# A change to a kernel

A Trainium2 kernel in raw Bass. Each change is traced through the code before it is run; then its result is given, and at the end why.

## The inputs

From the reference program:

~~~python
D_MODEL = 2048
BATCH = 1
SEQ = 256
DEPTH = 1
DEC_BATCH = 8
DEC_SEQ = 8
PAST_LEN = 2048
PAGE_SIZE = 128
MIX_WIDTH = D_MODEL
POOL_WIDTH = MIX_WIDTH // 2
POOL_WINDOWS = (2, 4, 8, 16)
POOL_GROUP = POOL_WIDTH // len(POOL_WINDOWS)
POOL_BUF = max(POOL_WINDOWS) - 1
RWKV_WIDTH = MIX_WIDTH - POOL_WIDTH
HEAD_DIM = 64
N_HEADS = RWKV_WIDTH // HEAD_DIM
DECAY_LORA = 64
AAA_LORA = 64
GATE_LORA = 160
SHIFT_WIDTH = 3 * RWKV_WIDTH + DECAY_LORA + AAA_LORA + GATE_LORA
PROJ_WIDTH = POOL_WIDTH + SHIFT_WIDTH
LNX_EPS = 64e-5
RMS_EPS = 1e-6
N_EXPERTS = 16
N_EXPERT_GROUPS = 4
EXPERTS_PER_GROUP = N_EXPERTS // N_EXPERT_GROUPS
TOP_K = 2
GROUP_SCORE_K = 2
D_EXPERT = D_MODEL // 2
MOE_BLOCK = 128
kernel_name = "hybrid_pool_rwkv7_moe_adaln_step"
~~~

The reference program's inputs, by name, type and shape:

~~~text
x_prompt: float32 [1, 256, 2048]
x_sample: float32 [8, 8, 2048]
state_wkv: float32 [1, 8, 16, 64, 64]
state_pool: float32 [1, 8, 15, 1024]
state_shift: float32 [1, 8, 3360]
c_prompt: float32 [1, 2048]
c_sample: float32 [8, 2048]
w_ada: float32 [1, 2048, 12288]
b_ada: float32 [1, 12288]
norm1_g: float32 [1, 2048]
norm2_g: float32 [1, 2048]
w_in: float32 [1, 2048, 4384]
w_pool: float32 [1, 4, 256, 256]
pool_scale: float32 [1, 1024]
mu_shift: float32 [1, 3360]
w0: float32 [1, 1024]
w2: float32 [1, 64, 1024]
a0: float32 [1, 1024]
a2: float32 [1, 64, 1024]
g2: float32 [1, 160, 1024]
k_k: float32 [1, 1024]
k_a: float32 [1, 1024]
r_k: float32 [1, 1024]
lnx_w: float32 [1, 1024]
lnx_b: float32 [1, 1024]
w_out: float32 [1, 2048, 2048]
w_router: float32 [2048, 16]
b_router: float32 [16]
w_gate: float32 [1, 16, 2048, 1024]
w_up: float32 [1, 16, 2048, 1024]
w_down: float32 [1, 16, 1024, 2048]
final_g: float32 [2048]
~~~

## The kernel

This version passes the check below. Parts that the changes do not touch are left out, as marked.

~~~python
from contextlib import ExitStack
import concourse.bass as bass
from concourse import mybir
from concourse.alu_op_type import AluOpType as ALU
ACT = mybir.ActivationFunctionType
AX = mybir.AxisListType
F32 = mybir.dt.float32
I32 = mybir.dt.int32
U32 = mybir.dt.uint32
P = 128
D = 2048
KT = D // P
# ... lines 13 to 24 left out
C = 64
# ... lines 26 to 30 left out
NE, NG, EPG = 16, 4, 4
FE = 1024
FT = FE // P
UNIT = 4096
SLOT = 64
MAXB = NE + (2 * T - 1) // SLOT
# ... lines 37 to 43 left out
def at(first, n=1):
    return slice(first, first + n) if isinstance(first, int) else bass.ds(first, n)
def earlier(eng, sem, turns, each=1):
    if not isinstance(turns, int) or turns > 0:
        eng.wait_ge(sem, turns * each)
class Order:
    def __init__(self, eng, sem, base=0):
        self.eng, self.sem, self.base, self.n = eng, sem, base, 0
    def did(self, ins):
        self.n += 1
        ins.then_inc(self.sem, 1)
        return ins
    def settle(self):
        self.eng.wait_ge(self.sem, self.base + self.n)
def clear(nc, sems):
    nums = sorted(s.num for s in sems)
    runs = []
# ... lines 61 to 70 left out
def build(nc, A, O):
    ctx = ExitStack()
    with ctx:
        def sb(name, shape, dt=F32, scope=None):
            return (scope or ctx).enter_context(nc.sbuf_tensor(name, shape, dt))
        own = {}
        def sem(name, scope=None):
            handle = (scope or ctx).enter_context(nc.semaphore(name))
            own.setdefault(id(scope), []).append(handle)
            return handle
        PS = ctx.enter_context(nc.psum_tensor("PS", [P, 8, 512], F32))
# ... lines 82 to 110 left out
        ld_w = [sem(f"ld_w{j}") for j in range(4)]
        ld_wide = [sem(f"ld_wide{j}") for j in range(3)]
        s_wo = [sem(f"s_wo{j}") for j in range(4)]
        w_out = A["w_out"][0].rearrange("(k p) n -> p k n", p=P)
        wx = ring[:, 0:2 * P * KT].rearrange("p (j k n) -> p j k n", j=2, k=KT)
        s_wx = [sem(f"s_wx{j}") for j in range(2)]
        x_early = ring[:, 2 * P * KT:2 * P * KT + 3 * T].rearrange("p (k t) -> p k t", k=3)
        s_xe = sem("s_xe")
        zrow = silT[:, :, :].rearrange("p k n -> p (k n)")[:, 0:27 * NC9].rearrange("p (j c) -> p j c", j=27)
        shift_out = sem("shift_out")
        past_pe, past_ve, past_pool = (sem(n) for n in "past_pe past_ve past_pool".split())
        phase_a(nc, A, O, sb, sem, prep, locals())
# ... lines 123 to 125 left out
        phase_b(nc, A, O, sb, sem, heads, locals())
        clear(nc, own[id(heads)])
        heads.close()
        phase_mix(nc, A, O, sb, sem, locals())
def phase_a(nc, A, O, sb, sem, sc, G):
    PS, ident, eps, PT, bT, adaT, silT = (G[k] for k in "PS ident eps PT bT adaT silT".split())
# ... lines 132 to 135 left out
    with ExitStack() as es:
# ... lines 137 to 148 left out
        t_raw, raw_ev, raw_out = (sem(n, sc) for n in "t_raw raw_ev raw_out".split())
        ld_x = [sem(f"ld_x{i}", sc) for i in range(3)]
        ld_c, ld_s, ld_p, ld_b, ld_pool = (sem(n, sc) for n in "ld_c ld_s ld_p ld_b ld_pool".split())
        ld_a = [sem(f"ld_a{j}", sc) for j in range(3)]
        hlo_ok, w1_done = (sem(n, sc) for n in "hlo_ok w1_done".split())
        id_ready, prow_zero, cs_ready = (sem(n, sc) for n in "id_ready prow_zero cs_ready".split())
        t_par, t_c, t_s, t_pool, t_x, x_evac, ada_mm, ada_used = (
            sem(n, sc) for n in "t_par t_c t_s t_pool t_x x_evac ada_mm ada_used".split())
        ada_copied, ada_red, par_ev, c_ev, sq_done, sqrt_done, xs_done, gp_seq, ve_seq, sil_a, x_evac2 = (
            sem(n, sc) for n in "ada_copied ada_red par_ev c_ev sq_done sqrt_done xs_done gp_seq ve_seq sil_a x_evac2".split())
        block = es.enter_context(nc.Block())
        @block.sync
        def _(sp):
            sp.dma_start(crow[0:1, :], A["c_prompt"]).then_inc(ld_c, 16)
            sp.dma_start(crow[1:NC9, :], A["c_sample"]).then_inc(ld_c, 16)
            def unit(n):
                c0 = GROUPS[n // 4] * P
                if n >= 3:
                    sp.wait_ge(ada_used, n - 2)
                sp.dma_start(part[n % 3], w_ada4[n % 4, :, :, c0:c0 + 1024]).then_inc(ld_a[n % 3], 16)
# ... lines 169 to 189 left out
        def _(act):
# ... lines 191 to 205 left out
            for i, (t0, n) in enumerate(TILES):
                nc.scalar.activation(ss2[0:n, i:i + 1], ss[0:n, i:i + 1], ACT.Sqrt, bias=eps[0:n, 0:1],
                                     scale=1.0 / D).then_inc(sqrt_done, 1)
            for k in range(0, KT, 2):
                act.wait_ge(t_x, k + 1)
                nc.scalar.copy(hT[:, k, :], PS[:, 4 + k % 4, 0:T]).then_inc(x_evac, 1)
# ... lines 212 to 230 left out
        def _(pe):
# ... lines 232 to 246 left out
            def unit(n):
                if n % 4 == 0 and n:
                    pe.wait_ge(ada_copied, n // 4)
                pe.wait_ge(ld_a[n % 3], 16 * (n // 3) + 16)
                for k in range(4):
                    kt = 4 * (n % 4) + k
                    for c in range(2):
                        g = 2 * c + k % 2
                        m = nc.tensor.matmul(PS[32 * g:32 * g + 32, 0, :], silT[:, kt, :],
                                             part[n % 3][:, k, 512 * c:512 * c + 512], start=(kt < 2),
                                             stop=(kt >= KT - 2), skip_group_check=True)
                m.then_inc(ada_used, 1)
# ... lines 259 to 399 left out
def modulate(nc, ve, o, hT, gs, sh, here=None, done=None, ks=range(0, KT, 4)):
# ... lines 401 to 422 left out
def phase_b(nc, A, O, sb, sem, sc, G):
    PS, ident, eps, PT, bT, adaT, silT, catT = (G[k] for k in "PS ident eps PT bT adaT silT catT".split())
# ... lines 425 to 430 left out
    with ExitStack() as es:
        t = lambda name, shape, dt=F32: sb(name, shape, dt, scope=sc)
        s = lambda names: [sem(n, None if n in ("ld_lora", "ld_sraw", "out_w", "out_p", "out_l", "out_m") else sc)
# ... lines 434 to 476 left out
        ld_a2 = [ld_a2, sem("ld_a3", sc)]
# ... lines 478 to 497 left out
        def states_out(eng, i, landed, rows=(0, 1)):
# ... lines 499 to 512 left out
        def masks(ve, o):
            ve.wait_ge(k_iota, 6)
            tt, ts = nc.vector.tensor_tensor, nc.vector.tensor_scalar
# ... lines 516 to 673 left out
        def _(pe):
# ... lines 675 to 683 left out
            def mixed(j, k, i, whole):
# ... lines 685 to 689 left out
                for r in (slice(0, P),) if whole else half:
                    nc.tensor.matmul(PS[r, j, 0:T], G["wo"][:, j, k, r], catT[:, k, :], start=(k == 0), stop=False,
                                     skip_group_check=True)
# ... lines 693 to 758 left out
            def pair(i, last):
# ... lines 760 to 767 left out
                def summed(bank, ones_, right):
                    for r in half:
                        m = nc.tensor.matmul(W[bank][r, 0:T], ones_[:, r], right[:, :], start=True, stop=True,
                                             skip_group_check=True)
# ... lines 772 to 814 left out
                def each(bank, left, right, start, stop, chunks=NCH):
                    for c in range(chunks):
                        for h, r in enumerate(half):
                            m = nc.tensor.matmul(W[bank][r, c * C:(c + 1) * C], left(c, h), right(c, h),
                                                 start=(start and c == 0), stop=(stop and c == chunks - 1),
                                                 skip_group_check=True)
# ... lines 821 to 849 left out
                for h, r in enumerate(half):
                    m = nc.tensor.matmul(W[2][r, 4 * C:5 * C], sgy[:, 1, :], ident[:, r], start=False, stop=False,
                                         skip_group_check=True)
                m.then_inc(t_g, 1)
                for h, r in enumerate(half):
                    nc.tensor.matmul(W[3][r, 4 * C:5 * C], ident[:, r], sgy[:, 0, :], start=True, stop=False,
                                     skip_group_check=True)
                ada(i, 1, 1)
                pe.wait_ge(bd_ok, 6 * i + 6)
                for c in range(4):
# ... lines 860 to 882 left out
                    for h, r in enumerate(half):
                        m = nc.tensor.matmul(W[1][r, 0:C], bkt[:, c, r], uv[:, c, r], start=True, stop=True,
                                             skip_group_check=True)
# ... lines 886 to 922 left out
            for k in range(KT - 1):
                nc.tensor.matmul(PS[:, 3, 0:T], G["wo"][:, 3, k, :], catT[:, k, :], start=(k == 0), stop=False,
                                 skip_group_check=True)
# ... lines 926 to 928 left out
        def _(act):
            act.wait_ge(k_zero, 1)
            for q in range(8):
# ... lines 932 to 943 left out
                nc.scalar.copy(plast[:, q % 2, :], bank[:, T - P:T]).then_inc(pool_in, 1)
                act.wait_ge(pool_in, q + 1)
                act.sem_inc(pre_ev, 1)
                if q == 5:
                    act.wait_ge(t_pt, 4)
                    nc.scalar.copy(ptok[:, :], PS[:, 3, :]).then_inc(ptok_ev, 1)
# ... lines 950 to 954 left out
            nc.scalar.copy(ptok[:, :], PS[:, 3, :]).then_inc(ptok_ev, 1)
# ... lines 956 to 961 left out
            def pair(i, last):
# ... lines 963 to 983 left out
                nc.scalar.copy(gg[:, :], W[3][:, 0:T]).then_inc(lev, 1)
# ... lines 985 to 1001 left out
                nc.scalar.copy(asum[:, :], PS[:, 3, :]).then_inc(a_cp, 1)
                act.wait_ge(t_tok, i + 1)
                nc.scalar.copy(bkt[:, :, :].rearrange("p c j -> p (c j)"), span(2, 5 * P)).then_inc(tok_ev, 1)
# ... lines 1005 to 1010 left out
                nc.scalar.copy(sgy[:, :, :].rearrange("p x t -> p (x t)"), W[3][:, 0:P]).then_inc(sg_ev, 1)
                for c in range(4):
                    now = slice(0, 5, 4) if c == 0 else slice(c, c + 1)
                    act.wait_ge(t_g, 4 * i + c + 1)
                    nc.scalar.copy(gs_[:, now, :], cut(W[2][:, 0:T])[:, now, :]).then_inc(g_ev, 1)
                    act.wait_ge(t_u, 4 * i + c + 1)
                    nc.scalar.copy(uv[half[1], now, half[1]], cut(W[0][:, 0:T])[half[1], now, :]).then_inc(u_ev2, 1)
                    if c == 1:
                        act.wait_ge(a_half, 4 * i + 4)
                        act.wait_ge(a_turn, 2 * i + 1)
                        nc.scalar.copy(asum[:, :], PS[:, 3, :]).then_inc(a_cp, 1)
                act.wait_ge(t_y, i + 1)
                nc.scalar.copy(yw[:, :], W[3][:, 0:T]).then_inc(yt_ev, 1)
# ... lines 1024 to 1029 left out
                nc.scalar.copy(pout[:, :], W[2][0:C, 0:P]).then_inc(so_ev, 1)
                nc.scalar.copy(sout[:, :, :].rearrange("p b j -> p (b j)"), W[1]).then_inc(so_ev, 1)
# ... lines 1032 to 1041 left out
        def _(ve):
# ... lines 1043 to 1086 left out
            def first(i, o):
# ... lines 1088 to 1090 left out
            first(0, o)
            o.settle()
            base = o.n
            def pair(i, last):
# ... lines 1095 to 1174 left out
                for n in range(1, LEVELS + 1):
# ... lines 1176 to 1186 left out
                    elif n == 3:
# ... lines 1188 to 1191 left out
                        if not last:
                            first(i + 1, o)
                nc.vector.scalar_tensor_tensor(out=rk[:, :], in0=zr[:, :], scalar=pc[:, K_RK:K_RK + 1], in1=k2[:, :],
                                               op0=ALU.mult, op1=ALU.mult).then_inc(rk_ok, 1)
                for c in range(4):
# ... lines 1197 to 1200 left out
                    end = lam[:, C * c + C - 1:C * c + C]
                    if c == 0:
                        nc.vector.tensor_scalar(st[:, :], W[1][:, 0:C], end, None, ALU.mult).then_inc(st_ok, 1)
                    else:
                        nc.vector.scalar_tensor_tensor(out=st[:, :], in0=W[1][:, 0:C], scalar=end, in1=stl[:, :],
# ... lines 1206 to 1248 left out
            with ve.Fori(1, PAIRS - 1) as i:
                pair(i, False)
            pair(PAIRS - 1, True)
def phase_mix(nc, A, O, sb, sem, G):
    PS, ident, eps, PT, adaT, catT, ring, wo, w_out, s_wo, past_pe, past_pool, ld_w = (
        G[k] for k in "PS ident eps PT adaT catT ring wo w_out s_wo past_pe past_pool ld_w".split())
    x2 = sb("x2", [P, 3, D])
    h2 = sb("h2", [P, 3, D])
# ... lines 1257 to 1259 left out
    nine = slice(C, C + NC9)
    gtr = x2[nine, 2, :]
    xt_dram, gate_dram, x_early, s_xe = (G[k] for k in "xt_dram gate_dram x_early s_xe".split())
    chosen, scores, sel, wts, dest = (sb(n, [P, 3, NE]) for n in "chosen scores sel wts dest".split())
# ... lines 1264 to 1270 stand in the diff
    token9 = sb("token9", [P, 3, NC9])
    ss4 = sb("ss4", [P, 3, 4])
    ssq = sb("ssq", [P, 8])
    cat = catT[:, :, :].rearrange("p k t -> p (k t)")
    gtm = cat[:, 0:2 * D].rearrange("p (v n) -> p v n", v=2)
    (s_x, s_br, s_rt, o_own, p_own, u_wo, gated, x2t_ok, ht_ok, t_back, xr_ev, sq_t, acc_ok, t_ss, ss_ok,
     sd_ok, t_rt, rt_ev, t_sb, sb_ev, t_sr, sr_ev, t_lg, lg_ok, sc_ok, t_hb, hb_ev, ch_ok, t_pos, k_own, a_own,
     s_fg, s_fin, y_out, t_gt, s_ev, gt_ev, rz, t_sh, sh_ev, t_pb, pb_ev, g_out, s_gt, be_ok) = (
        sem("m_" + n) for n in ("s_x s_br s_rt o_own p_own u_wo gated x2t_ok ht_ok t_back xr_ev sq_t acc_ok t_ss "
                                "ss_ok sd_ok t_rt rt_ev t_sb sb_ev t_sr sr_ev t_lg lg_ok sc_ok t_hb hb_ev ch_ok t_pos "
                                "k_own a_own s_fg s_fin y_out t_gt s_ev gt_ev rz t_sh sh_ev t_pb pb_ev g_out s_gt be_ok").split())
    (pick_ok, t_pk, xs_ev, t_xt, xt_ev, act_ev, up_ev, t_at, at_ev, dn_ev, pw_ok, t_pw, pw_ev, t_sc, sc_ev,
     x_ok, p2, w_own, sq_ok, f_own, fin_own, yg_ok, xd_ok, xs0_ev, xt0_ev) = (
# ... lines 1284 to 1289 stand in the diff
    w_down = A["w_down"][0].rearrange("e (q p k) n -> e q p (k n)", q=4, p=P)
    def load_unit(eng, e, u):
        src = (w_gate, w_up)[u % 2][at(e), u // 2] if u < 8 else w_down[at(e), u - 8]
        eng.dma_start(ring[:, (u % 6) * UNIT:(u % 6 + 1) * UNIT], src.rearrange("e p n -> p (e n)")).then_inc(ld_e[u % 6], 16)
    shrow = ring[0:NC9, 3 * UNIT:3 * UNIT + 27 * P]
    def unit(u, n):
        return ring[:, (u % 6) * UNIT:(u % 6 + 1) * UNIT].rearrange("p (k n) -> p k n", n=n)
    def gather(pe, b, rows9=None):
        pe.wait_ge(pick_ok, b + 1)
        for i, (t0, n) in enumerate(TILES):
            m = nc.tensor.matmul(PS[nine, 7, 0:SLOT], token9[0:n, i, :], pick[0:n, i, :], start=(i == 0), stop=(i == 2))
        m.then_inc(t_pb, 1)
        for i in range(3):
            if i == 2:
                pe.wait_ge(pb_ev, b + 1)
                if rows9 is not None:
                    pe.wait_ge(rows9, 4)
            for c in range(4):
                m = nc.tensor.matmul(PS[C * (c % 2):C * (c % 2) + C, 4 + c // 2, :], pick[:, i, :], hrow[:, c, i, :],
                                     start=(i == 0), stop=(i == 2), skip_group_check=True)
        m.then_inc(t_pk, 1)
    def picked_shift(ve, b):
        ve.wait_ge(t_pb, b + 1)
        nc.vector.tensor_copy(pick[nine, 2, :], PS[nine, 7, 0:SLOT]).then_inc(pb_ev, 1)
    def picks(ve, b):
        earlier(ve, t_pk, b)
        for i in range(3):
            ts_ = nc.vector.tensor_scalar(pick2[:, i, :], slotf[:, :], d01[:, 0, i:i + 1], None, ALU.is_equal)
        ts_.then_inc(p2, 1)
        ve.wait_ge(p2, 2 * b + 1)
        for i, (t0, n) in enumerate(TILES):
            m = nc.vector.scalar_tensor_tensor(out=pick[0:n, i, :], in0=slotf[0:n, :], scalar=d01[0:n, 1, i:i + 1],
                                               in1=pick2[0:n, i, :], op0=ALU.is_equal, op1=ALU.add)
        m.then_inc(pick_ok, 1)
        ve.wait_ge(pick_ok, b + 1)
        nc.vector.tensor_scalar(slotf[:, :], slotf[:, :], float(SLOT), None, ALU.add).then_inc(p2, 1)
        ve.wait_ge(p2, 2 * b + 2)
# ... lines 1327 to 1335 left out
    sum4 = mt("sum4", [P, NE])
    pairT = cat[:, 2 * D:2 * D + KT * (32 + NC9)].rearrange("p (k c) -> p k c", k=KT)
    sb4, srt = mt("sb4", [P, NE]), mt("srt", [P, 3, NE])
# ... lines 1339 to 1344 left out
    lower, first, steps = mt("lower", [P, EPG, EPG]), mt("first", [P, NG]), mt("steps", [P, T // SLOT])
    count = mt("count", [P, NE])
    flat = over[:, :, :, :].rearrange("p a e j -> p (a e j)")
    full = flat[:, 0:NE * (T // SLOT)].rearrange("p (e k) -> p e k", e=NE)
    near, far = (flat[:, n:n + 3 * NE].rearrange("p (i e) -> p i e", i=3) for n in (96, 144))
    small = mt("small", [P, 16, 3])
    nb = mt("nb", [P, 4, NE])
    browt = mt("browt", [P, NE])
    be = sqb[0:1, :, :].rearrange("p j t -> p (j t)")[:, 0:32 * NE].rearrange("p (b e) -> p b e", b=32)
# ... lines 1354 to 1359 left out
    logit = mt("logit", [P, 3, NE])
# ... lines 1361 to 1363 left out
    def mix_sync(sp):
        sp.dma_start(mg[:, 3:KT, :], xt_dram[:, 3 * T:KT * T].rearrange("p (k t) -> p k t", t=T)).then_inc(s_x, 16)
        sp.wait_ge(rz, 1)
        sp.dma_start(wrt[:, :, 0:NE], A["w_router"].rearrange("(k p) e -> p k e", p=P)).then_inc(s_rt, 16)
        sp.dma_start(browt[:, :], A["b_router"].partition_broadcast(P)).then_inc(s_br, 16)
        for n in range(6, KT):
# ... lines 1370 to 1378 left out
            elif n in (10, 11, 13):
                if n == 11:
                    sp.wait_ge(u_wo, 6)
                elif n == 13:
# ... lines 1383 to 1387 left out
    def mix_gpsimd(pool):
# ... lines 1389 to 1398 left out
        own(nc.gpsimd.memset(hflat[:, 960 + KT * T:3 * D], 0.0))
# ... lines 1400 to 1425 left out
        for g in range(NG):
            own(nc.gpsimd.memset(first[:, g:g + 1], float(NG - g)))
# ... lines 1428 to 1438 left out
    def mix_tensor(pe):
        def product(g, j):
# ... lines 1441 to 1450 left out
            if n < 4:
                for h in range(2):
                    r = slice(64 * h, 64 * h + 64)
                    m = nc.tensor.matmul(PS[r, j, 0:T], w[:, KT - 1, r], catT[:, KT - 1, :], start=False,
                                         stop=True, skip_group_check=True)
# ... lines 1456 to 1461 left out
        def router(g, tiles=range(4)):
            pe.wait_ge(ht_ok, 4 * g + tiles[-1] + 1)
            for j in tiles:
                m = nc.tensor.matmul(PS[32 * j:32 * j + 32, 7, 0:T], wrt[:, 4 * g + j, :], hT[:, 4 * g + j, :],
                                     start=(g == 0), stop=(4 * g + j >= KT - 5), skip_group_check=True)
            if g == 3:
                m.then_inc(t_rt, 1)
        def shifts(first, last):
            for j in range(first, last):
# ... lines 1471 to 1557 left out
        nc.tensor.matmul(PS[:, 1, 112:160], ones[:, :], picked, start=True, stop=True, skip_group_check=True
# ... lines 1559 to 1568 left out
        gather(pe, 0, s_ev)
    def mix_scalar(act):
        nc.scalar.activation(ssq[:, 3:4], eps[:, 0:1], ACT.Sqrt)
        for h, (first, last) in enumerate(((0, 16), (16, 27))):
            act.wait_ge(t_sh, h + 1)
            nc.scalar.copy(shrow[:, first * P:last * P], PS[0:NC9, 4:8, :].rearrange("p c n -> p (c n)")
                           [:, 0:(last - first) * P]).then_inc(sh_ev, 1)
# ... lines 1576 to 1582 left out
        def rows(g):
            act.wait_ge(t_back, g + 1)
            for i, (t0, n) in enumerate(TILES):
                nc.scalar.copy(x2[0:n, i, 512 * g:512 * g + 512], PS[0:n, 4 + i, :]).then_inc(xr_ev, 1)
# ... lines 1587 to 1589 left out
        nc.scalar.copy(sb4[:, :], PS[:, 7, 320:336]).then_inc(sb_ev, 1)
        act.wait_ge(t_sr, 1)
        nc.scalar.copy(srt[:, :, :].rearrange("p i e -> p (i e)"), PS[:, 7, 336:384]).then_inc(sr_ev, 1)
# ... lines 1593 to 1600 left out
        nc.scalar.copy(rlg[0:96, 0:T], PS[0:96, 7, 0:T])
        nc.scalar.copy(rlg[96:P, 0:T], PS[96:P, 7, 0:T]).then_inc(rt_ev, 1)
        square(15)
        act.wait_ge(t_ss, 1)
        nc.scalar.activation(ssq[:, 4:7], PS[:, 4:7, 0:1].rearrange("p i o -> p (i o)"), ACT.Sqrt, bias=eps[:, 0:1], scale=1.0 / D
                             ).then_inc(ss_ok, 1)
        nc.scalar.activation(ssq[:, 7:8], eps[:, 0:1], ACT.Sigmoid)
        act.wait_ge(lg_ok, 1)
        nc.scalar.activation(scores[:, :, :], logit[:, :, :], ACT.Sigmoid).then_inc(sc_ok, 1)
        for q, (is_h, i, c) in enumerate(ROWS):
            n = TILES[i][1]
            act.wait_ge(t_hb, 3 * (q // 3) + 3)
            if is_h:
                m = nc.scalar.activation(hrow[0:n, c, i, :], PS[0:n, HB[q % 6], :], ACT.Copy, scale=ssq[0:n, 4 + i:5 + i])
            else:
                m = nc.scalar.copy(x2[0:n, i, 512 * c:512 * c + 512], PS[0:n, HB[q % 6], :])
            m.then_inc(hb_ev, 1)
        for c in range(4):
            act.wait_ge(t_gt, c + 1)
            nc.scalar.copy(hrow[nine, c, 2, :], PS[0:NC9, SB[c], :]).then_inc(s_ev, 1)
        for c in range(4):
            nc.scalar.copy(gtr[:, 512 * c:512 * c + 512], PS[32:32 + NC9, SB[c], :]).then_inc(gt_ev, 1)
    def mix_vector(ve):
        o = Order(ve, o_own)
        tt, ts = nc.vector.tensor_tensor, nc.vector.tensor_scalar
# ... lines 1626 to 1628 left out
        step(ts(gs2[:, :, :], adaT[:, SC_M:SC_M + KT, :], 1.0, None, ALU.add))
        step(tt(gs2[:, :, :], gs2[:, :, :], PT[:, R_G2:R_G2 + KT].unsqueeze(2).broadcast_to([P, KT, NC9]), ALU.mult))
        o.did(nc.vector.tensor_reduce(sum4[:, :], ident[:, :].rearrange("p (g e) -> p e g", g=4)[:, 0:NE, :], AX.X,
# ... lines 1632 to 1635 left out
        for n in range(KT):
# ... lines 1637 to 1649 left out
            o.did(ts(hT[:, n, 0:NP_TOK], out[:, 0:NP_TOK], gs2[:, n, 0:1], None, ALU.mult))
# ... lines 1651 to 1653 left out
        step(nc.vector.reciprocal(ssq[:, 4:7], ssq[:, 4:7]))
        ve.wait_ge(t_lg, 1)
        ve.wait_ge(sr_ev, 1)
        step(tt(logit[:, :, :], PS[:, 0:3, 0:NE],
                ssq[:, 4:7].unsqueeze(2).broadcast_to([P, 3, NE]), ALU.mult))
# ... lines 1659 to 1662 left out
        step(tt(sel[:, :, :], scores[:, :, :], browt[:, :].unsqueeze(1).broadcast_to([P, 3, NE]), ALU.add))
# ... lines 1664 to 1690 left out
        step(tt(eq, eq, first[:, :].unsqueeze(1).broadcast_to([P, 3, NG]), ALU.mult))
# ... lines 1692 to 1702 left out
        step(ts(small[:, 2, :], small[:, 2, :], 1e-37, None, ALU.max))
        step(nc.vector.reciprocal(small[:, 2, :], small[:, 2, :]))
        step(tt(wts[:, :, :], wts[:, :, :], small[:, 2, :].unsqueeze(2).broadcast_to([P, 3, NE]), ALU.mult))
        ve.wait_ge(t_pos, 1)
        step(nc.vector.tensor_reduce(count[:, :], PS[:, 1, 112:160].rearrange("p (i e) -> p e i", i=3), AX.X, ALU.add))
        step(tt(full[:, :, :], count[:, :].unsqueeze(2).broadcast_to([P, NE, T // SLOT]),
                steps[:, :].unsqueeze(1).broadcast_to([P, NE, T // SLOT]), ALU.is_gt))
# ... lines 1710 to 1712 left out
        step(ts(nb[:, 2, :], nb[:, 2, :], float(SLOT), None, ALU.mult))
        step(tt(dest[:, :, :], PS[:, 1, 64:112].rearrange("p (i e) -> p i e", e=NE),
                nb[:, 2, :].unsqueeze(1).broadcast_to([P, 3, NE]), ALU.add))
        big = 8192.0
        o.did(nc.vector.scalar_tensor_tensor(out=near[:, :, :], in0=dest[:, :, :], scalar=-big, in1=chosen[:, :, :],
                                             op0=ALU.add, op1=ALU.mult))
        o.did(nc.vector.scalar_tensor_tensor(out=far[:, :, :], in0=dest[:, :, :], scalar=1.0, in1=chosen[:, :, :],
                                             op0=ALU.add, op1=ALU.mult))
# ... lines 1721 to 1724 left out
        o.did(ts(d01[:, 0, :], d01[:, 0, :], big, None, ALU.add))
        o.did(ts(d01[:, 1, :], d01[:, 1, :], -1.0, None, ALU.add))
        o.settle()
        picks(ve, 0)
        picked_shift(ve, 0)
        o.did(tt(be[:, :, :], nb[0:1, 1, :].unsqueeze(1).broadcast_to([1, 32, NE]),
                 bnum[:, :].unsqueeze(2).broadcast_to([1, 32, NE]), ALU.is_le))
        o.did(tt(odd[:, :], bnum[:, 0:32:2], nb[0:1, 1, NE - 1:NE].broadcast_to([1, 16]), ALU.is_lt))
        for v, k in ((near, 0), (far, 1)):
            o.did(tt(v[:, :, :], dest[:, :, :], d01[:, k, :].unsqueeze(2).broadcast_to([P, 3, NE]), ALU.is_equal))
        o.settle()
        o.did(nc.vector.tensor_reduce(bef[:, :], be[:, :, :], AX.X, ALU.add))
        o.did(nc.vector.tensor_reduce(npair[:, 1:2], odd[:, :], AX.X, ALU.add))
        for v in (near, far):
# ... lines 1739 to 1750 stand in the diff
    with ExitStack() as es:
        t = lambda name, shape: sb(name, shape, scope=es)
        xs = t("xs", [P, 2, 512])
        xt = t("xt", [P, KT, SLOT])
        sgt = t("sgt", [P, FE // 2])
        att = t("att", [P, FT // 2, 2, SLOT])
        pw = t("pw", [P, 2, 3, SLOT])
        pwt = t("pwt", [P, T])
        ysb = t("ysb", [P, 4, 512])
        tmp = t("tmp", [P, 2, 512])
        fg = h2[:, 0, :]
# ... lines 1762 to 1767 stand in the diff
        last = [(i, *TILES[i], c) for i in (2, 0, 1) for c in range(4)]
        LB = (2, 3, 0, 1, 6, 7)
        ysg = ring[:, 0:D].rearrange("p (c n) -> p c n", c=4)
        @block.sync
        def _(sp):
            mix_sync(sp)
            for u in range(6, 12):
                sp.wait_ge(used[u % 6], 1)
                load_unit(sp, 0, u)
            sp.wait_ge(be_ok, 1)
            n = blocks(sp)
            with sp.Fori(1, n) as b:
                e = sp.value_load(bei[0:1, bass.ds(b, 1)], min_val=0, max_val=NE - 1)
# ... lines 1781 to 1789 stand in the diff
            for h in range(2):
                sp.wait_ge(s_fin, 3 + h)
                sp.dma_start(O["y_prompt"][0, P:2 * P, h * D // 2:(h + 1) * D // 2],
                             x2[:, 1, h * D // 2:(h + 1) * D // 2]).then_inc(y_out, 16)
            sp.wait_ge(y_out, 64)
        @block.tensor
        def _(pe):
            mix_tensor(pe)
            def gather_turn(b):
                pe.wait_ge(xs_ev, b + 1)
                for q in range(2):
                    for m_ in range(4):
                        m = nc.tensor.transpose(PS[:, 6 + q, m_ * P:(m_ + 1) * P], xs[:, q, m_:512:4], ident[:, :])
                m.then_inc(t_xt, 1)
            def send_back(j, r):
                i, t0, n_, c = back[r]
                if r == 0:
                    pe.wait_ge(dn_ev, j * 2)
                    pe.wait_ge(pw_ev, j * 2)
# ... lines 1809 to 1815 stand in the diff
                    for c in range(2):
                        u = 2 * q + c
                        pe.wait_ge(ld_e[u % 6], 32 * b + 16 * (u // 6) + 16)
                        for k in range(4):
                            for g in range(2):
                                m = nc.tensor.matmul(PS[C * g:C * g + C, c, :], xt[:, 4 * q + k, :],
                                                     unit(u, FE)[:, k, 512 * g:512 * g + 512],
                                                     start=(q == 0 and k == 0), stop=(q == 3 and k == 3),
                                                     skip_group_check=True)
                            if k == 3:
                                m.then_inc(used[u % 6], 1)
                            step = 4 * q + 2 * c + k // 2
                            if k % 2 and 1 <= step <= NBK and h == 0 and not isinstance(j, int):
# ... lines 1829 to 1842 stand in the diff
                for i in range(3):
                    m = nc.tensor.matmul(PS[side[h], 2, i * P:(i + 1) * P], pw[:, 0, i, :], ident[:, :],
# ... lines 1845 to 1861 stand in the diff
            gather_turn(0)
            pe.wait_ge(xt0_ev, 1)
            experts(0, 0)
# ... lines 1865 to 1879 stand in the diff
                    pe.wait_ge(xd_ok, r - 9)
                nc.tensor.matmul(PS[0:n_, LB[r % 6], :], pwt[:, t0:t0 + n_], (ysb if i == 2 else ysg)[:, c, :], start=True,
                                 stop=True).then_inc(t_sc, 1)
        @block.scalar
        def _(act):
            mix_scalar(act)
            def gather_out(b):
# ... lines 1887 to 1903 stand in the diff
                m.then_inc(dn_ev, 1)
            act.wait_ge(t_pk, 1)
            nc.scalar.copy(xs[:, 0, :], PS[:, 4, :]).then_inc(xs_ev, 1)
            act.wait_ge(t_xt, 1)
            nc.scalar.copy(xt[:, 8:16, :].rearrange("p (h m) s -> p m h s", h=2),
                           PS[:, 7, :].rearrange("p (m h s) -> p m h s", m=4, h=2)).then_inc(xt0_ev, 1)
            experts(0, 0)
# ... lines 1911 to 1919 stand in the diff
                    act.wait_ge(x_ok, n * NBK + r + 3)
                else:
                    act.wait_ge(xd_ok, r - 3)
                nc.scalar.activation(h2[0:n_, 1, 512 * c:512 * c + 512], x2[0:n_, i, 512 * c:512 * c + 512], ACT.Square,
                                     accum_out=ss4[0:n_, i, c:c + 1]).then_inc(sq_ok, 1)
                if c == 3:
                    act.wait_ge(f_own, r // 4 + 1)
                    nc.scalar.activation(ssq[0:n_, 4 + i:5 + i], ssq[0:n_, i:i + 1], ACT.Sqrt, bias=eps[0:n_, 0:1],
                                         scale=1.0 / D).then_inc(a_own, 1)
        @block.vector
        def _(ve):
            mix_vector(ve)
            def turned(b):
                ve.wait_ge(t_xt, b + 1)
                for q in range(2):
                    m = nc.vector.tensor_copy(xt[:, 8 * q:8 * q + 8, :].rearrange("p (h m) s -> p m h s", h=2),
                                              PS[:, 6 + q, :].rearrange("p (m h s) -> p m h s", m=4, h=2))
                m.then_inc(xt_ev, 1)
            def gated_rows(b, r):
                i, t0, n_, c = back[r]
                ve.wait_ge(t_sc, NBK * b + r + 1)
# ... lines 1941 to 1959 stand in the diff
            ve.wait_ge(t_xt, 1)
            nc.vector.tensor_copy(xt[:, 0:8, :].rearrange("p (h m) s -> p m h s", h=2),
                                  PS[:, 6, :].rearrange("p (m h s) -> p m h s", m=4, h=2)).then_inc(xt_ev, 1)
            experts(0, 0)
# ... lines 1964 to 1972 stand in the diff
                ve.wait_ge(sq_ok, 4 * at_ + 4)
                o.did(nc.vector.tensor_reduce(ssq[0:n_, i:i + 1], ss4[0:n_, i, :], AX.X, ALU.add))
            def inverse(at_, i):
                n_ = TILES[i][1]
                ve.wait_ge(a_own, at_ + 1)
                nc.vector.reciprocal(ssq[0:n_, 4 + i:5 + i], ssq[0:n_, 4 + i:5 + i]).then_inc(fin_own, 1)
                ve.wait_ge(fin_own, at_ + 1)
            def finish(i, lo, hi):
                n_ = TILES[i][1]
                xx = x2[0:n_, i, lo:hi]
                nc.vector.scalar_tensor_tensor(out=xx, in0=xx, scalar=ssq[0:n_, 4 + i:5 + i], in1=fg[0:n_, lo:hi],
                                               op0=ALU.mult, op1=ALU.mult).then_inc(s_fin, 1)
# ... lines 1985 to 1993 stand in the diff
                if i == 2:
                    ve.wait_ge(x_ok, n * NBK + r + 1)
                    nc.vector.tensor_tensor(tmp[0:n_, r % 2, :], PS[0:n_, LB[r % 6], :], gtm[0:n_, 1, 512 * c:512 * c + 512],
                                            ALU.mult).then_inc(sc_ev, 1)
                else:
                    xx = x2[0:n_, i, 512 * c:512 * c + 512]
                    nc.vector.tensor_tensor(xx, xx, PS[0:n_, LB[r % 6], :], ALU.add).then_inc(xd_ok, 1)
                if r == 8:
                    squares(0, 2)
# ... lines 2003 to 2009 stand in the diff
            squares(2, 1)
            inverse(2, 1)
            for h in range(2):
                finish(1, h * D // 2, (h + 1) * D // 2)
        @block.gpsimd
        def _(pool):
# ... lines 2016 to 2040 left out
            def add(b, r):
                i, t0, n_, c = back[r]
                pool.wait_ge(sc_ev, NBK * b + r + 3)
                xx = x2[0:n_, i, 512 * c:512 * c + 512]
                nc.gpsimd.tensor_tensor(xx, xx, tmp[0:n_, r % 2, :], ALU.add).then_inc(x_ok, 1)
            weights(0)
            weights(1)
            with pool.Fori(1, n) as j:
                for r in range(NBK):
                    add(j, r)
                weights(j * 2)
                weights(j * 2 + 1)
            for r in range(4):
                c = last[r][3]
# ... lines 2055 to 2060 stand in the diff
OUTPUTS = [("y_prompt", (1, NP_TOK, D)), ("y_sample", (NB, NL, D)), ("wkv_p", (1, 1, RW // HD, HD, HD)),
           ("pool_p", (1, 1, BUF, PW)), ("shift_p", (1, 1, SH)), ("wkv_s", (1, NB, RW // HD, HD, HD)),
           ("pool_s", (1, NB, BUF, PW)), ("shift_s", (1, NB, SH))]
def kernel(**inputs):
# ... lines 2065 to 2069 left out
    A = {n: nc.dram_tensor(f"in_{n}", arrays[f"in_{n}"].shape, F32, kind="ExternalInput").ap() for n in INPUTS}
# ... lines 2071 to 2074 left out
~~~

## The check

Each version is built for the chip and then run in the instruction-level simulator with its race detector on. The run must end, and the outputs must be finite and agree with the reference within bounds. A version can fail by a data race, a semaphore race, a deadlock, NaN or inf, wrong values, a read of memory that it has not written, or a refusal by the build. The simulator fills memory that was never written with NaN and refuses most reads of bytes that still belong to an earlier tile.

## Change 1, to the kernel above

~~~diff
--- before.py
+++ after.py
@@ -1264,7 +1264,7 @@
     d01 = sb("d01", [P, 2, 3])
     w01 = sb("w01", [P, 2, 3])
     bei = sb("bei", [1, 64], I32)
-    odd, npair = sb("odd", [1, 16]), sb("npair", [1, 2])
+    odd, npair = sb("odd", [1, 16]), sb("npair", [1, 3])
     slotf, slotw = sb("slotf", [P, SLOT]), sb("slotw", [P, SLOT])
     pick = sb("pick", [P, 3, SLOT])
     pick2 = sb("pick2", [P, 3, SLOT])
@@ -1284,6 +1284,7 @@
         sem("e_" + n) for n in ("pick_ok t_pk xs_ev t_xt xt_ev act_ev up_ev t_at at_ev dn_ev pw_ok t_pw pw_ev "
                                 "t_sc sc_ev x_ok p2 w_own sq_ok f_own fin_own yg_ok xd_ok xs0_ev xt0_ev").split())
     ld_e = [sem(f"ld_e{j}") for j in range(6)]
+    dn_half, yl_ev, p_fin = (sem("e_" + n) for n in "dn_half yl_ev p_fin".split())
     used = [sem(f"used{j}") for j in range(6)]
     w_gate = A["w_gate"][0].rearrange("e (q p k) n -> e q p (k n)", q=4, p=P)
     w_up = A["w_up"][0].rearrange("e (q p k) n -> e q p (k n)", q=4, p=P)
@@ -1739,12 +1740,13 @@
             o.did(tt(v[:, :, :], v[:, :, :], wts[:, :, :], ALU.mult))
         o.settle()
         o.did(ts(npair[:, 0:1], npair[:, 1:2], 2.0, None, ALU.mult))
+        o.did(ts(npair[:, 2:3], npair[:, 1:2], -1.0, None, ALU.add))
         o.did(ts(bef[:, :], bef[:, :], float(NE - 1), None, ALU.min))
         for v, k in ((near, 0), (far, 1)):
             o.did(nc.vector.tensor_reduce(w01[:, k, :], v[:, :, :], AX.X, ALU.add))
         o.settle()
         o.did(nc.vector.tensor_copy(bei[:, 0:32], bef[:, :]))
-        o.did(nc.vector.tensor_copy(bei[:, 32:34], npair[:, :]))
+        o.did(nc.vector.tensor_copy(bei[:, 32:35], npair[:, :]))
         o.settle()
         ve.sem_inc(be_ok, 1)
     mixing.close()
@@ -1762,6 +1764,7 @@
         block = es.enter_context(nc.Block())
         blocks = lambda eng: eng.value_load(bei[0:1, 32:33], min_val=NE, max_val=MAXB + 1)
         pairs = lambda eng: eng.value_load(bei[0:1, 33:34], min_val=NE // 2, max_val=(MAXB + 1) // 2)
+        before_last = lambda eng: eng.value_load(bei[0:1, 34:35], min_val=NE // 2 - 1, max_val=(MAXB + 1) // 2 - 1)
         side = [slice(C * h, C * h + C) for h in range(2)]
         back = [(i, t0, n, c) for i, (t0, n) in enumerate(TILES) for c in range(4)]
         NBK = len(back)
@@ -1781,9 +1784,10 @@
                 for u in range(12):
                     sp.wait_ge(used[u % 6], 2 * b + u // 6)
                     load_unit(sp, e, u)
-            sp.wait_ge(t_pk, n + 1)
+            sp.wait_ge(t_pk, n)
             sp.dma_start(fg, A["final_g"].partition_broadcast(P)).then_inc(s_fg, 16)
             sp.wait_ge(s_fin, 1)
+            sp.wait_ge(p_fin, 1)
             sp.dma_start(O["y_sample"].rearrange("b l d -> (b l) d"), x2[0:C, 2, :]).then_inc(y_out, 16)
             sp.wait_ge(s_fin, 2)
             sp.dma_start(O["y_prompt"][0, 0:P], x2[:, 0, :]).then_inc(y_out, 16)
@@ -1809,7 +1813,7 @@
                 pe.wait_ge(sc_ev, NBK * j + r + 1)
                 nc.tensor.matmul(PS[0:n_, 2 + r % 2, :], pwt[:, t0:t0 + n_], ysb[:, c, :], start=True,
                                  stop=True).then_inc(t_sc, 1)
-            def experts(j, h):
+            def experts(j, h, end=False):
                 b = j * 2 + h
                 pe.wait_ge(xt_ev, b + 1)
                 for q in range(4):
@@ -1829,14 +1833,16 @@
                                 send_back(j, step - 1)
                 if h == 1:
                     pe.wait_ge(dn_ev, b)
-                gather(pe, b + 1)
+                if not end:
+                    gather(pe, b + 1)
                 pe.wait_ge(act_ev, 2 * b + 2)
                 pe.sem_inc(past_pe, 1)
                 for f in range(FT // 2):
                     m = nc.tensor.transpose(PS[:, 3, f * P:(f + 1) * P],
                                             sgt[:, 256 * (f // 2) + f % 2:256 * (f // 2) + 256:2], ident[:, :])
                 m.then_inc(t_at, 1)
-                gather_turn(b + 1)
+                if not end:
+                    gather_turn(b + 1)
                 pe.wait_ge(pw_ok, b + 1)
                 pe.wait_ge(sc_ev, NBK * j + NBK + 2)
                 pe.sem_inc(past_pe, 1)
@@ -1845,17 +1851,22 @@
                                          start=(i == 0), stop=(i == 2), skip_group_check=True)
                 m.then_inc(t_pw, 1)
                 pe.wait_ge(at_ev, b + 1)
-                pe.wait_ge(xs_ev, b + 2)
+                if not end:
+                    pe.wait_ge(xs_ev, b + 2)
                 for q in range(4):
                     u = 8 + q
                     pe.wait_ge(ld_e[u % 6], 32 * b + 32)
-                    for k in range(2):
-                        for c in range(4):
-                            m = nc.tensor.matmul(PS[C * (c % 2):C * (c % 2) + C, 4 + c // 2, :],
-                                                 att[:, 2 * (q % 2) + k, q // 2, :],
-                                                 unit(u, D)[:, k, 512 * c:512 * c + 512],
-                                                 start=(q == 0 and k == 0), stop=(q == 3 and k == 1),
-                                                 skip_group_check=True)
+                    order = [(k, c) for k in range(2) for c in range(4)]
+                    if end and q == 3:
+                        order = [(k, c) for v in range(2) for k in range(2) for c in (2 * v, 2 * v + 1)]
+                    for k, c in order:
+                        m = nc.tensor.matmul(PS[C * (c % 2):C * (c % 2) + C, 4 + c // 2, :],
+                                             att[:, 2 * (q % 2) + k, q // 2, :],
+                                             unit(u, D)[:, k, 512 * c:512 * c + 512],
+                                             start=(q == 0 and k == 0), stop=(q == 3 and k == 1),
+                                             skip_group_check=True)
+                        if end and q == 3 and (k, c) == (1, 1):
+                            m.then_inc(dn_half, 1)
                     m.then_inc(used[u % 6], 1)
             pe.sem_inc(t_sc, NBK)
             pe.wait_ge(xs0_ev, 1)
@@ -1865,15 +1876,18 @@
             experts(0, 1)
             pe.wait_ge(be_ok, 1)
             n = pairs(pe)
-            with pe.Fori(1, n) as j:
+            final = before_last(pe)
+            with pe.Fori(1, final) as j:
                 experts(j, 0)
                 experts(j, 1)
-            pe.wait_ge(dn_ev, n * 2)
+            experts(final, 0)
+            experts(final, 1, True)
             pe.wait_ge(pw_ev, n * 2)
-            pe.wait_ge(xt_ev, n * 2 + 1)
             for r, (i, t0, n_, c) in enumerate(last):
-                if r == 4:
-                    pe.wait_ge(yg_ok, 3)
+                if r < 4:
+                    pe.wait_ge(yl_ev, r + 1)
+                elif r < 8:
+                    pe.wait_ge(yg_ok, r - 2)
                 if 6 <= r < 10:
                     pe.wait_ge(sc_ev, n * NBK + r - 3)
                 elif r >= 10:
@@ -1887,17 +1901,24 @@
                 act.wait_ge(t_pk, b + 1)
                 nc.scalar.copy(xs[:, 0, :], PS[:, 4, :])
                 nc.scalar.copy(xs[:, 1, :], PS[:, 5, :]).then_inc(xs_ev, 1)
-            def experts(j, h):
+            def experts(j, h, end=False):
                 b = j * 2 + h
                 act.wait_ge(used[7 % 6], 2 * b + 2)
                 earlier(act, t_at, b)
                 nc.scalar.activation(sgt[:, :], PS[:, 0, :], ACT.Sigmoid).then_inc(up_ev, 1)
-                gather_out(b + 1)
+                if not end:
+                    gather_out(b + 1)
                 act.wait_ge(t_at, b + 1)
                 nc.scalar.copy(att[:, :, :, :].rearrange("p f g s -> p (f g s)"), PS[:, 3, :]).then_inc(at_ev, 1)
                 act.wait_ge(t_pw, b + 1)
                 act.wait_ge(t_sc, NBK * j + NBK)
                 nc.scalar.copy(pwt[side[h], :], PS[side[h], 2, 0:T]).then_inc(pw_ev, 1)
+                if end:
+                    for c in range(4):
+                        if c % 2 == 0:
+                            act.wait_ge(*((dn_half, 1), (used[11 % 6], 2 * b + 2))[c // 2])
+                        nc.scalar.copy(ysb[side[h], c, :], PS[side[c % 2], 4 + c // 2, :]).then_inc(yl_ev, 1)
+                    return
                 act.wait_ge(used[11 % 6], 2 * b + 2)
                 for c in range(2):
                     m = nc.scalar.copy(ysb[side[h], c::2, :], PS[side[c], 4:6, :])
@@ -1911,9 +1932,12 @@
             experts(0, 1)
             act.wait_ge(be_ok, 1)
             n = pairs(act)
-            with act.Fori(1, n) as j:
+            final = before_last(act)
+            with act.Fori(1, final) as j:
                 experts(j, 0)
                 experts(j, 1)
+            experts(final, 0)
+            experts(final, 1, True)
             nc.scalar.activation(ssq[:, 7:8], eps[:, 0:1], ACT.Sqrt)
             for r, (i, t0, n_, c) in enumerate(last):
                 if i == 2:
@@ -1941,19 +1965,22 @@
                 ve.wait_ge(x_ok, NBK * b + r + 1)
                 nc.vector.tensor_tensor(tmp[0:n_, r % 2, :], PS[0:n_, 2 + r % 2, :],
                                         gtm[0:n_, i // 2, 512 * c:512 * c + 512], ALU.mult).then_inc(sc_ev, 1)
-            def experts(j, h):
+            def experts(j, h, end=False):
                 b = j * 2 + h
-                picks(ve, b + 1)
+                if not end:
+                    picks(ve, b + 1)
                 if h == 0 and not isinstance(j, int):
                     ve.wait_ge(s_gt, 16 * NC9)
                     for r in range(NBK):
                         gated_rows(j, r)
-                picked_shift(ve, b + 1)
+                if not end:
+                    picked_shift(ve, b + 1)
                 ve.wait_ge(up_ev, b + 1)
                 nc.vector.tensor_tensor(sgt[:, :], sgt[:, :], PS[:, 0, :], ALU.mult).then_inc(act_ev, 1)
                 ve.wait_ge(act_ev, 2 * b + 1)
                 nc.vector.tensor_tensor(sgt[:, :], sgt[:, :], PS[:, 1, :], ALU.mult).then_inc(act_ev, 1)
-                turned(b + 1)
+                if not end:
+                    turned(b + 1)
             ve.sem_inc(sc_ev, 2 + NBK)
             ve.wait_ge(t_pk, 1)
             nc.vector.tensor_copy(xs[:, 1, :], PS[:, 5, :]).then_inc(xs0_ev, 1)
@@ -1964,9 +1991,12 @@
             experts(0, 1)
             ve.wait_ge(be_ok, 1)
             n = pairs(ve)
-            with ve.Fori(1, n) as j:
+            final = before_last(ve)
+            with ve.Fori(1, final) as j:
                 experts(j, 0)
                 experts(j, 1)
+            experts(final, 0)
+            experts(final, 1, True)
             o = Order(ve, f_own)
             def squares(at_, i):
                 n_ = TILES[i][1]
@@ -1985,9 +2015,10 @@
             prompt = gtm[:, 0, :].rearrange("p (c n) -> p c n", c=4)
             ve.wait_ge(used[0], n * 4)
             nc.vector.tensor_tensor(ysg[side[0], :, :], ysb[side[0], :, :], prompt[side[0], :, :], ALU.mult).then_inc(yg_ok, 1)
-            ve.wait_ge(dn_ev, n * 2)
-            for c in range(2):
-                nc.vector.tensor_tensor(ysg[side[1], c::2, :], PS[side[c], 4:6, :], prompt[side[c], c::2, :], ALU.mult
+            for c in range(4):
+                if c % 2 == 0:
+                    ve.wait_ge(*((dn_half, 1), (used[5], n * 4))[c // 2])
+                nc.vector.tensor_tensor(ysg[side[1], c, :], PS[side[c % 2], 4 + c // 2, :], prompt[side[c % 2], c, :], ALU.mult
                                         ).then_inc(yg_ok, 1)
             for r, (i, t0, n_, c) in enumerate(last):
                 ve.wait_ge(t_sc, n * NBK + r + 1)
@@ -2003,7 +2034,7 @@
                 if r == 9:
                     inverse(0, 2)
                     ve.wait_ge(s_fg, 16)
-                    finish(2, 0, D)
+                    finish(2, D // 2, D)
                     squares(1, 0)
             inverse(1, 0)
             finish(0, 0, D)
@@ -2055,6 +2086,11 @@
                 pool.wait_ge(sc_ev, n * NBK + r + 3)
                 xx = x2[0:C, 2, 512 * c:512 * c + 512]
                 nc.gpsimd.tensor_tensor(xx, xx, tmp[0:C, r % 2, :], ALU.add).then_inc(x_ok, 1)
+            pool.wait_ge(fin_own, 1)
+            pool.wait_ge(s_fg, 16)
+            xx = x2[0:C, 2, 0:D // 2]
+            nc.gpsimd.scalar_tensor_tensor(out=xx, in0=xx, scalar=ssq[0:C, 6:7], in1=fg[0:C, 0:D // 2], op0=ALU.mult,
+                                           op1=ALU.mult).then_inc(p_fin, 1)
 INPUTS = ["x_prompt", "x_sample", "state_wkv", "state_pool", "state_shift", "c_prompt", "c_sample", "w_ada", "b_ada",
           "norm1_g", "norm2_g", "w_in", "w_pool", "pool_scale", "mu_shift", "w0", "w2", "a0", "a2", "g2", "k_k", "k_a",
           "r_k", "lnx_w", "lnx_b", "w_out", "w_router", "b_router", "w_gate", "w_up", "w_down", "final_g"]
~~~

### Trace

1. Hunks in order.
 - `npair` grows to [1,3]. New semaphores `dn_half`, `yl_ev`, `p_fin`.
 - `npair[:,2:3]` = pairs−1, copied to `bei[:,32:35]`. New `before_last` load of `bei[34]`.
 - sync: `t_pk` wait goes from n+1 to n, and `p_fin` joins the y_sample wait.
 - tensor: `experts(..., end)` skips `gather`, `gather_turn` and the `xs_ev` wait. The last q=3 is reordered with `dn_half`. The loop is peeled. Tail waits become `yl_ev` and `yg_ok`.
 - scalar: the last block copies banks 4 and 5 to `ysb` in four pieces on `yl_ev`.
 - vector: the last block skips picks and turns. `ysg` is built in four pieces on `dn_half`/`used[5]` instead of `dn_ev`. `finish(2)` covers half.
 - gpsimd: finishes the other half of x2 tile 2.

2. Is `bei[34]` written before any engine loads it? `npair[:, 2:3]` reads `npair[:, 1:2]` after an `o.settle()`. The copy into `bei[:, 32:35]` stands after the next settle, and `be_ok` is raised after a third. The loads shown on tensor, scalar and vector follow `wait_ge(be_ok, 1)`. `bei` has 64 columns, and 32 block numbers end at 31.

3. Trip counts. With n pairs, blocks 0 and 1 run first, then j=1..n−2, then `final`=n−1, so blocks 0..2n−1 all run. For n=8, final=7 and the blocks are 14 and 15. `final` is not a Python int, so `send_back` and `gated_rows` still run in `experts(final, 0)`. The sync loop still loads weights for every block below `blocks`=2n.

4. Gather counts. `gather(pe,0)` plus one per block 0..2n−2 makes 2n. Scalar's `gather_out`, vector's `picks`, `picked_shift` and `turned`, and tensor's `gather_turn` all skip the same last turn. Block 2n−1 needs `xt_ev` 2n, which `turned(2n-1)` supplies. On sync `n` counts blocks, so `wait_ge(t_pk, n)` is reached and follows the last read of `hrow` before `fg` is loaded. No wait for a count of 2n+1 is left in the printed parts.

5. Does the skipped `xs_ev` wait expose banks 4 and 5? Their last users before block 2n−1's down product are gather 2n−1 and block 2n−2's down result. `if h == 1: pe.wait_ge(dn_ev, b)` stands outside the `end` test with b=2n−1, so the down result is evacuated. The gather's rows were copied to `xs` before `gather_turn(2n-1)`, which waited `xs_ev`. Closed there.

6. Reordered down product at q=3: (0,0),(0,1),(1,0),(1,1),(0,2),(0,3),(1,2),(1,3). Columns c=0,1 lie in bank 4 and c=2,3 in bank 5, so `dn_half` on (1,1) marks bank 4 finished. The final `m` is (1,3) and carries `used[5]`, bringing it to 4n (units 5 and 11, two per block). Scalar's 2b+2 with b=2n−1 is also 4n.

7. Column mapping. The old `ysb[side[h], c::2]` came from `PS[side[c], 4:6]`. The new column c comes from `PS[side[c % 2], 4 + c // 2]`, which is the same cell. Earlier readers of `ysb[side[1]]` are finished by scalar's standing wait `t_sc ≥ NBK*j + NBK`.

8. Tail on tensor. For r<4, `yl_ev` r+1 covers column r of side 1, and side 0 was covered by the `dn_ev` wait of step 5. For r=4..7, `yg_ok` r−2 is 2..5, and vector raises one for side 0 plus four. Banks 2, 3, 0, 1, 6, 7 are free by `pw_ev` 2n, `at_ev` 2n, `act_ev` 4n and `xt_ev` 2n. The count at r=6, n·NBK+3, is what tail row 0's `sc_ev` gives after the credit of 2+NBK.

9. Vector's first `ysg` piece reads `ysb[side[0]]`, written by scalar in block 2n−2. `turned(2n)` used to lie between them. `up_ev` 2n, waited by vector, is raised by a later scalar instruction. The Trainium skill's page on PSUM calls the ScalarE queue strict FIFO, and engine-attached updates fire on completion, so the writer precedes. `used[0]` = 4n frees ring slot 0 for `ysg`.

10. Can scalar and vector now read bank 4 together? Scalar:
 `act.wait_ge(*((dn_half, 1), (used[11 % 6], 2 * b + 2))[c // 2])` then `nc.scalar.copy(ysb[side[h], c, :], PS[side[c % 2], 4 + c // 2, :])`.
 Vector:
 `ve.wait_ge(*((dn_half, 1), (used[5], n * 4))[c // 2])` then `tensor_tensor(ysg..., PS[side[c % 2], 4 + c // 2, :], ...)`.
 Both are released by one increment and begin with c=0: bank 4, partitions 0-63. They continue with c=1 at partitions 64-127, then bank 5 in the same way. Nothing passes between the two streams: `yl_ev` goes only to tensor, and so does `yg_ok`.

11. The deleted line `ve.wait_ge(dn_ev, n * 2)` held vector until scalar's copies had finished, so the old reads of these banks were serial. The Trainium skill's page on PSUM says any two different engines in one bank and quadrant at once raise `PSUM_COLLISION`, ScalarE-read with VectorE-read included, and that colliding reads mostly return wrong data. Could another wait separate them? Scalar has waited `t_pw` and `t_sc` and copied `pwt`; vector has multiplied `ysg` side 0. Both can finish before the last down product's first half, since neither needs `dn_half`. The overlap is therefore the expected schedule.

12. gpsimd finish. `fin_own` ≥1 follows `a_own`, which follows scalar's squares of rows 0-3. These waited `x_ok` n·NBK+3..+6, so all four adds and the reads of x2 are over. Scalar column `ssq[0:C, 6:7]` is tile 2's, and vector now writes only D/2..D. All operands are in SBUF. `p_fin` precedes the y_sample DMA. The Trainium skill does not forbid this form on GpSimd.

13. Deadlock: tensor raises `dn_half` with no dependence on the tail, and scalar and vector both proceed from it. Nothing circular appears.

14. Weighing. Counts, peeled loop, mapping and the gpsimd half hold. The one fault is the unordered reading of banks 4 and 5 by scalar and vector, released by the same semaphore into the same quadrants where `dn_ev` formerly separated them. Both are reads, so a checker of bytes alone would let them by and the values would agree; a checker that applies the bank rule would stop there. The forecast is a PSUM bank conflict, with that doubt kept.

Verdict before the run: it fails with a data race (chance of passing: 42 in 100).

### Result

The version was refused by the build.

~~~text
ValueError: I-7081: Engine Pool is invalid for TensorScalarPtr instruction. Must be DVE. A scalar_tensor_tensor runs only on the Vector engine (DVE), and the compiler refuses the program. Use nc.vector.scalar_tensor_tensor
  line 2108, in kernel: build(nc, A, O)
  line 129, in build: phase_mix(nc, A, O, sb, sem, locals())
  line 2045, in phase_mix: @block.gpsimd
  line 2092, in _: nc.gpsimd.scalar_tensor_tensor(out=xx, in0=xx, scalar=ssq[0:C, 6:7], in1=fg[0:C, 0:D // 2], op0=ALU.mult,
~~~

## Trying a fix

The message refuses `nc.gpsimd.scalar_tensor_tensor` at line 2092, in the `@block.gpsimd` body. The build turns it into a TensorScalarPtr instruction, which engine Pool may not run. Change 1 added that call to finish columns 0 to D/2 of x2 tile 2; step 12 checked its waits but wrongly accepted its form. No other printed call has this slip. Pool already runs `nc.gpsimd.tensor_tensor`, so two of those, with the `ssq` column broadcast, keep the half on Pool. The second reads what the first wrote, so it needs a wait on `p_fin`, and sync then needs count 2. The refusal also hides the fault of steps 10 and 11: scalar and vector read banks 4 and 5 together. Vector should start each bank after scalar's two `yl_ev` increments for it.

~~~diff
--- before.py
+++ after.py
@@ -1788,5 +1788,5 @@
             sp.dma_start(fg, A["final_g"].partition_broadcast(P)).then_inc(s_fg, 16)
             sp.wait_ge(s_fin, 1)
-            sp.wait_ge(p_fin, 1)
+            sp.wait_ge(p_fin, 2)
             sp.dma_start(O["y_sample"].rearrange("b l d -> (b l) d"), x2[0:C, 2, :]).then_inc(y_out, 16)
             sp.wait_ge(s_fin, 2)
@@ -2018,5 +2018,5 @@
             for c in range(4):
                 if c % 2 == 0:
-                    ve.wait_ge(*((dn_half, 1), (used[5], n * 4))[c // 2])
+                    ve.wait_ge(yl_ev, c + 2)
                 nc.vector.tensor_tensor(ysg[side[1], c, :], PS[side[c % 2], 4 + c // 2, :], prompt[side[c % 2], c, :], ALU.mult
                                         ).then_inc(yg_ok, 1)
@@ -2090,6 +2090,7 @@
             pool.wait_ge(s_fg, 16)
             xx = x2[0:C, 2, 0:D // 2]
-            nc.gpsimd.scalar_tensor_tensor(out=xx, in0=xx, scalar=ssq[0:C, 6:7], in1=fg[0:C, 0:D // 2], op0=ALU.mult,
-                                           op1=ALU.mult).then_inc(p_fin, 1)
+            nc.gpsimd.tensor_tensor(xx, xx, ssq[0:C, 6:7].broadcast_to([C, D // 2]), ALU.mult).then_inc(p_fin, 1)
+            pool.wait_ge(p_fin, 1)
+            nc.gpsimd.tensor_tensor(xx, xx, fg[0:C, 0:D // 2], ALU.mult).then_inc(p_fin, 1)
 INPUTS = ["x_prompt", "x_sample", "state_wkv", "state_pool", "state_shift", "c_prompt", "c_sample", "w_ada", "b_ada",
           "norm1_g", "norm2_g", "w_in", "w_pool", "pool_scale", "mu_shift", "w0", "w2", "a0", "a2", "g2", "k_k", "k_a",
~~~

Both Pool instructions are now plain `tensor_tensor` multiplies, and the DMA of y_sample waits for the second. The product keeps its order, scale first and then `fg`. `yl_ev` 2 and 4 follow `dn_half` and the last `used[5]`, so they cover tensor's writes and also keep scalar out of the bank that vector reads. Scalar needs nothing from vector there, so no cycle arises. Remaining risks are a broadcast operand on Pool and an unseen fault in the peeled loop. Chance of passing: 82 in 100.

The patched version passed the check.

The patched version passes, so the build accepts both Pool multiplies and the run confirms their order and `p_fin` count 2; it was not run on a chip. The patch cures the refusal. The `yl_ev` hunk was not tested alone, so the pass does not prove it was needed for the check. It gives up vector starting each bank beside scalar. By quadrant, `yl_ev` `c + 1` before every piece would also keep them apart.

## Why change 1 failed

The message states the deciding rule: a `scalar_tensor_tensor` belongs to the Vector engine alone. Before the change every printed call of it, `finish` included, was on `nc.vector`; splitting `finish` put half of it on Pool in the same form.

A second fault lay behind the refusal, found by reading and shown by no run. The Trainium skill's page on PSUM forbids two engines in one bank and quadrant at once, reads included. The deleted `dn_ev` wait in the vector tail had kept scalar and vector apart there.

On a chip. The build refuses this version, so no program exists and nothing reaches a chip.

The trace in hindsight. Step 12 went wrong. Its last sentence took a prohibition that was not found for proof that the Pool instruction is legal. It checked memory and ordering but not whether Pool has the instruction. The printed code gave a warning: every other `scalar_tensor_tensor` is on `nc.vector`, while the printed Pool arithmetic in `add` is a plain `tensor_tensor`. That suggests the doubt; the rule itself is in the message only.

The suspicion in steps 10 and 11, of scalar and vector reading one bank together, follows from the printed waits and the collision rule, but no run tested it alone, as the build stopped first. The patched version does not have it: vector enters bank 4 after `yl_ev` 2 and bank 5 after `yl_ev` 4. Step 14 ranked this first, though a build refusal comes before any simulated conflict. Its statement that the gpsimd half holds is false, since that half is what the build refused, and so is its claim that the bank reads are "The one fault".

To carry over. When a change moves part of a Vector computation to Pool, check first that the exact instruction form exists on Pool; `scalar_tensor_tensor` does not, and finding no prohibition is no permission.
